# A change to a kernel

A Trainium2 kernel in Tile. Each change is traced through the code before it is run; then its result is given, and at the end why.

## The inputs

From the reference program:

~~~python
D_MODEL = 2048
BATCH = 1
SEQ = 256
DEPTH = 2
DEC_BATCH = 1
DEC_SEQ = 64
PAST_LEN = 512
CHUNK = 64
N_EVEN = (DEPTH + 1) // 2
N_ODD = DEPTH // 2
MLA_HEADS = 8
Q_RANK = 512
KV_RANK = 512
NOPE_DIM = 128
ROPE_DIM = 64
V_DIM = 128
ROPE_THETA = 10000.0
MLA_SCALE = (NOPE_DIM + ROPE_DIM) ** -0.5
MLA_QBLK = 128
MASK_NEG = -1e30
POOL_WINDOWS = (2, 4, 8, 16)
POOL_GROUPS = len(POOL_WINDOWS)
POOL_WIDTH = D_MODEL - MLA_HEADS * V_DIM
POOL_GROUP_DIM = POOL_WIDTH // POOL_GROUPS
POOL_KEEP = max(POOL_WINDOWS) - 1
IN_EVEN = Q_RANK + KV_RANK + ROPE_DIM + POOL_WIDTH
C_HEADS = 16
HEAD_F = 128
HEAD_I = D_MODEL // C_HEADS
C_FDIM = C_HEADS * HEAD_F
C_IDIM = C_HEADS * HEAD_I
IN_ODD = 2 * C_FDIM + 2 * C_IDIM
HGRN_BLK = 32
F_MIN = 1e-30
D_FF = 5632
CONV_W = 3
EPS = 1e-6
kernel_name = "mla_pool_hgrn2_convffn_stream_step"
F32 = jnp.float32
~~~

The reference program's inputs, by name, type and shape:

~~~text
x_prompt: float32 [1, 256, 2048]
x_sample: float32 [1, 64, 2048]
cache_mla_latent: float32 [1, 1, 512, 512]
cache_mla_krope: float32 [1, 1, 512, 64]
state_pool: float32 [1, 1, 15, 1024]
state_hgrn: float32 [1, 1, 16, 128, 128]
state_ffn_conv: float32 [2, 1, 2, 11264]
g_mix: float32 [2, 2048]
g_ffn: float32 [2, 2048]
g_final: float32 [2048]
w_in_a: float32 [1, 2048, 2112]
g_qa: float32 [1, 512]
w_qb: float32 [1, 512, 1536]
g_kva: float32 [1, 512]
w_uk: float32 [1, 512, 8, 128]
w_uv: float32 [1, 512, 8, 128]
w_pool: float32 [1, 4, 256, 256]
pool_scale: float32 [1, 1024]
w_out_a: float32 [1, 2048, 2048]
w_in_c: float32 [1, 2048, 8192]
lb_param: float32 [1, 2048]
g_onorm: float32 [1, 128]
w_out_c: float32 [1, 2048, 2048]
w_up: float32 [2, 2048, 11264]
conv_w: float32 [2, 3, 11264]
conv_b: float32 [2, 11264]
w_down: float32 [2, 5632, 2048]
~~~

## The kernel

This version passes the check below. Parts that the changes do not touch are left out, as marked.

~~~python
import numpy as np
import concourse.bacc as bacc
import concourse.bass as bass
import concourse.tile as tile
from concourse import mybir
from concourse.bass_utils import run_bass_kernel_spmd
F32 = mybir.dt.float32
F32R = mybir.dt.float32r
U8 = mybir.dt.uint8
AF = mybir.ActivationFunctionType
ALU = mybir.AluOpType
AX = mybir.AxisListType
P = 128
D = 2048
KD = D // P
LP, LS = 256, 64
T = LP + LS
PAST = 512
NKEY = T + PAST
DFF = 5632
MFF = DFF // P
QF = 11
NQ = MFF // QF
HEADS = 8
RD = 64
SCALE = (128 + RD) ** -0.5
CHEADS = 16
EPS = 1e-6
F_MIN = 1e-30
WINDOWS = (2, 4, 8, 16)
KEEP = 15
SUB = 8
CH = 8
RAW = 4
AHEAD = 3
NTILES = 6160
V_MIX, V_FFN, V_FIN, V_QA, V_KVA, V_PS, V_LB, V_ON, V_CNT, NV = 0, 32, 64, 80, 84, 88, 96, 112, 113, 129
LEVELS = (1, 2, 4, 8, 16, 32, 64)
class Trunk:
    def __init__(self, nc, tc, io):
        self.nc, self.tc, self.io = nc, tc, io
        self.order = []
        self.uid = 0
        self.pending = []
        self.bgs = []
        self.next_hi = self.next_lo = 0
    def name(self, s="t"):
        self.uid += 1
        return f"{s}{self.uid}"
    def psum(self):
        return self.ps.tile([P, 512], F32, tag="ps", name=self.name("ps"))
    def quad(self, dt=F32):
        return self.qp.tile([P, 4, T], dt, tag="q", name=self.name("q"))
    def tmp(self, tag, shape, dt=F32, bufs=2, pool=None):
        return (pool or self.tp).tile(shape, dt, tag=tag, bufs=bufs, name=self.name(tag))
    def load_chunk(self, c):
        if c * CH >= NTILES:
            return
        t = self.wp.tile([P, CH, P], F32, tag="raw", bufs=RAW, name=self.name("raw"))
        self.nc.sync.dma_start(t, self.io["w"][c].rearrange("p (t m) -> p t m", t=CH))
        self.raw[c] = t
    def split_hi(self, s):
        per = CH // SUB
        c, o = s // per, (s % per) * SUB
        hi = self.wp.tile([P, SUB, P], F32R, tag="whi", bufs=AHEAD + 1, name=self.name("whi"))
        self.nc.scalar.copy(hi, self.raw[c][:, o:o + SUB])
        self.whl[s] = [hi, None]
    def split_lo(self, s):
        per = CH // SUB
        c, o = s // per, (s % per) * SUB
        lo = self.wp.tile([P, SUB, P], F32R, tag="wlo", bufs=AHEAD + 1, name=self.name("wlo"))
        self.nc.vector.tensor_tensor(lo, self.raw[c][:, o:o + SUB], self.whl[s][0].bitcast(F32), op=ALU.subtract)
        self.whl[s][1] = lo
        if o + SUB == CH:
            del self.raw[c]
            self.load_chunk(c + RAW)
    def start_stream(self):
        self.raw, self.whl = {}, {}
        for c in range(RAW):
            self.load_chunk(c)
    def split_ahead(self, hi, lo):
        last = NTILES // SUB - 1
        while self.next_hi <= min(hi, last):
            self.split_hi(self.next_hi)
            self.next_hi += 1
        while self.next_lo <= min(lo, last):
            self.split_lo(self.next_lo)
            self.next_lo += 1
    def next_w(self, key, k, m):
        n = len(self.order)
        self.order.append((key, k, m))
        s, i = divmod(n, SUB)
        if i == 0:
            self.whl.pop(s - 1, None)
            self.split_ahead(s + AHEAD, s + AHEAD - 1)
        if i == 5:
            self.split_ahead(-1, s + AHEAD)
        hi, lo = self.whl[s]
        self.wpos = hi, lo, i
        return hi[:, i], lo[:, i]
    def next_w2(self, key, k, m):
        self.next_w(key, k, m)
        self.next_w(key, k, m + 1)
        hi, lo, i = self.wpos
        assert i % 2 == 1
        return tuple(t[:, i - 1:i + 1].rearrange("p a m -> p (a m)") for t in (hi, lo))
    def later(self, tiles, fn):
        self.pending.append([tiles, fn])
    def flush(self):
        while self.pending:
            todo, self.pending = self.pending, []
            for _, fn in todo:
                fn()
    def tick(self):
        for e in self.pending:
            e[0] -= 1
        due = [e for e in self.pending if e[0] <= 0]
        if due:
            self.pending = [e for e in self.pending if e[0] > 0]
            for e in due:
                e[1]()
        for e in list(self.bgs):
            e[1] -= 1
            if e[1] <= 0:
                self.step_bg(e)
    def add_bg(self, gen, delay):
        self.bgs.append([gen, delay])
    def step_bg(self, e):
        try:
            e[1] = next(e[0])
        except StopIteration:
            self.bgs.remove(e)
    def drain_bg(self):
        while self.bgs:
            self.step_bg(self.bgs[0])
    def mm(self, acc, key, k, m, xs, first, last):
        wh, wl = self.next_w(key, k, m)
        xh, xl = xs
        t = self.nc.tensor
        t.matmul(acc, wh, xh, start=first, stop=False)
        t.matmul(acc, wh, xl, start=False, stop=False)
        t.matmul(acc, wl, xh, start=False, stop=last)
        self.tick()
    def gemm(self, key, ms, ks, xs, evac, first=1, rest=1, tail=0, on_k=None, before=None):
        groups = [ms[:first]]
        i = first
        while i < len(ms):
            groups.append(ms[i:i + rest])
            i += rest
        for gi, g in enumerate(groups):
            accs = [self.psum()[:, :T] for _ in g]
            if gi == 0 and tail:
                steps = [(j, k) for j in range(len(g)) for k in ks[:-tail]]
                steps += [(j, k) for j in range(len(g)) for k in ks[-tail:]]
            else:
                steps = [(j, k) for k in ks for j in range(len(g))]
            for j, k in steps:
                if gi == 0 and on_k is not None and j == 0:
                    on_k(k)
                self.mm(accs[j], key, k, g[j], xs(k), k == ks[0], k == ks[-1])
            if gi == 0 and before is not None:
                before()
            for j, m in enumerate(g):
                evac(m, accs[j])
    def split_scaled(self, hi, lo, src, g, wait=0):
        self.nc.scalar.activation(hi, src, AF.Copy, scale=g)
        self.soon(wait, lambda: self.nc.vector.scalar_tensor_tensor(
            lo, src, g, hi.bitcast(F32), op0=ALU.mult, op1=ALU.subtract))
    def split_plain(self, hi, lo, src, wait=0):
        self.nc.scalar.copy(hi, src)
        self.soon(wait, lambda: self.nc.vector.tensor_tensor(lo, src, hi.bitcast(F32), op=ALU.subtract))
    def soon(self, wait, fn):
        if wait:
            self.later(wait, fn)
        else:
            fn()
    def new_ssq(self):
        return self.cp.tile([P, T], F32, tag="ssq", bufs=2, name=self.name("ssq"))
    def add_sq(self, ssq, src, first, wait=0):
        nc = self.nc
        if first:
            nc.scalar.activation(ssq, src, AF.Square)
        else:
            sq = self.cp.tile([P, T], F32, tag="sq", bufs=2, name=self.name("sq"))
            nc.scalar.activation(sq, src, AF.Square)
            self.soon(wait, lambda: nc.vector.tensor_add(ssq, ssq, sq))
    def std(self, ssq, n):
        p = self.psum()[:, :T]
        self.nc.tensor.matmul(p, self.ones, ssq, start=True, stop=True)
        std = self.cp.tile([P, T], F32, tag="std", bufs=1, name=self.name("std"))
        self.nc.scalar.activation(std, p, AF.Sqrt, bias=self.eps, scale=1.0 / n)
        return std
    def rstd(self, std, tag="rstd", bufs=2):
        r = self.cp.tile([P, T], F32, tag=tag, bufs=bufs, name=self.name(tag))
        self.nc.vector.reciprocal(r, std)
        return r
    def vec(self, i):
        return self.vecs[:, i:i + 1]
    def xt(self, k):
        return self.x[k // 4][:, k % 4]
    def begin_norm(self, gbase):
        self.xh = [self.quad(F32R) for _ in range(4)]
        self.xl = [self.quad(F32R) for _ in range(4)]
        self.ssq = self.new_ssq()
        self.gbase = gbase
    def prep(self, k, wait=2):
        src = self.xt(k)
        self.split_scaled(self.xh[k // 4][:, k % 4], self.xl[k // 4][:, k % 4], src, self.vec(self.gbase + k), wait)
        self.add_sq(self.ssq, src, k == 0, wait)
    def end_norm(self):
        std = self.std(self.ssq, D)
        def end():
            self.r = self.rstd(std)
        self.later(3, end)
    def spread(self, held, evac, start=4, step=4):
        self.later(start, self.end_norm)
        for i, (m, acc) in enumerate(held):
            self.later(start + 7 + step * i, lambda m=m, acc=acc: evac(m, acc))
    def xs(self, k):
        return self.xh[k // 4][:, k % 4], self.xl[k // 4][:, k % 4]
    def add_x(self, m, acc):
        self.nc.vector.tensor_add(self.xt(m), acc, self.xt(m))
    def run(self):
        nc, tc, io = self.nc, self.tc, self.io
        with (
            tc.tile_pool(name="cp", bufs=1) as self.cp,
            tc.tile_pool(name="wp", bufs=1) as self.wp,
            tc.tile_pool(name="qp", bufs=20) as self.qp,
            tc.tile_pool(name="ps", bufs=8, space=bass.MemoryType.PSUM) as self.ps,
        ):
            cp = self.cp
            self.vecs = cp.tile([P, NV], F32, name="vecs")
            nc.scalar.dma_start(self.vecs, io["vecs"])
            self.x = [self.quad() for _ in range(4)]
            nc.scalar.dma_start(self.x[0], io["x"][0])
            self.start_stream()
            for i in range(1, 4):
                nc.scalar.dma_start(self.x[i], io["x"][i])
            self.mats = cp.tile([P, 3, P], F32, name="mats")
            nc.gpsimd.dma_start(self.mats, io["mats"])
            self.ones, self.ident, self.perm = (self.mats[:, i] for i in range(3))
            self.eps = cp.tile([P, 1], F32, name="eps")
            nc.gpsimd.memset(self.eps, EPS)
            self.layer0()
            self.ffn(0, V_MIX + KD)
            self.layer1()
            self.ffn(1, None)
            self.final()
        assert len(self.order) == NTILES, len(self.order)
    def layer0(self):
        nc, tc, io = self.nc, self.tc, self.io
        with tc.tile_pool(name="l0", bufs=1) as self.tp:
            tp = self.tp
            self.latT = tp.tile([P, 4, NKEY], F32, name="latT")
            self.kpe = tp.tile([P, NKEY], F32, name="kpe")
            self.latn = tp.tile([P, 7, 512], F32, name="latn")
            self.rope = tp.tile([P, 2, T], F32, name="rope")
            for dst, src in (
                (self.rope, io["rope"]), (self.latT[:, :, T:], io["latT"]),
                (self.kpe[:, T:], io["kpe"]),
                (self.latn[LS:, 2], io["latn"][LS:, 0]), (self.latn[:, 3:], io["latn"][:, 1:]),
            ):
                nc.gpsimd.dma_start(dst, src)
            with tc.tile_pool(name="l0a", bufs=1) as self.sp:
                ys = self.project()
                self.flush()
            with tc.tile_pool(name="l0b", bufs=1) as self.sp:
                self.attention(ys)
    def project(self):
        nc, io = self.nc, self.io
        poolst = self.sp.tile([P, 8, KEEP], F32, name="poolst")
        poolout = self.sp.tile([P, 8, 2, KEEP], F32, name="poolout")
        nc.gpsimd.dma_start(poolst, io["poolst"])
        self.split_ahead(0, 0)
        self.begin_norm(V_MIX)
        for k in range(3):
            self.prep(k, 0)
        self.split_ahead(1, 1)
        def on_k(k):
            if k + 3 < KD:
                self.prep(k + 3)
        ckv = self.quad()
        st = {}
        def evac_kv(m, acc):
            if m == 0:
                st["ssq"] = self.new_ssq()
            nc.vector.tensor_tensor(ckv[:, m], acc, self.r, op=ALU.mult)
            self.add_sq(st["ssq"], ckv[:, m], m == 0, 2)
        pre = []
        self.gemm("kv", list(range(4)), list(range(KD)), self.xs, lambda m, acc: pre.append((m, acc)), first=4,
                  on_k=on_k)
        self.spread(pre, evac_kv)
        def evac_rope(m, acc):
            kr = self.tmp("kr", [P, T], bufs=1)
            nc.vector.tensor_tensor(kr, acc, self.r, op=ALU.mult)
            self.later(4, lambda: self.rotate(kr, [(self.kpe[:, :T], slice(0, P))]))
            self.later(8, lambda: nc.gpsimd.dma_start(io["o_kpe"], self.kpe[:RD, :T]))
        self.gemm("rope", [0], list(range(KD)), self.xs, evac_rope)
        def lat_std():
            st["std"] = self.std(st["ssq"], 512)
        def lat_norm():
            rkv = self.rstd(st["std"], tag="rkv", bufs=1)
            for m in range(4):
                nc.vector.scalar_tensor_tensor(
                    self.latT[:, m, :T], ckv[:, m], self.vec(V_KVA + m), rkv, op0=ALU.mult, op1=ALU.mult)
            nc.gpsimd.dma_start(io["o_lat"], self.latT[:, :, :T])
            self.lath, self.latl = self.quad(F32R), self.quad(F32R)
            nc.scalar.copy(self.lath[:, :, :LP], self.latT[:, :, :LP])
            self.later(4, lambda: nc.vector.tensor_tensor(
                self.latl[:, :, :LP], self.latT[:, :, :LP], self.lath[:, :, :LP].bitcast(F32), op=ALU.subtract))
        def lat_tr(i, n):
            p = self.psum()
            for m in range(4):
                nc.tensor.transpose(p[:, m * P:(m + 1) * P], self.latT[:, m, i * P:(i + 1) * P], self.ident)
            nc.scalar.copy(self.latn[:n, i], p[:n])
        self.later(16, lat_std)
        self.later(20, lat_norm)
        for i, n in enumerate((P, P, LS)):
            self.later(40 + 4 * i, lambda i=i, n=n: lat_tr(i, n))
        cq = self.quad()
        sq = {}
        def evac_q(m, acc):
            if m == 0:
                sq["ssq"] = self.new_ssq()
                sq["h"], sq["l"] = self.quad(F32R), self.quad(F32R)
            nc.vector.tensor_tensor(cq[:, m], acc, self.r, op=ALU.mult)
            self.add_sq(sq["ssq"], cq[:, m], m == 0, 2)
            self.split_scaled(sq["h"][:, m], sq["l"][:, m], cq[:, m], self.vec(V_QA + m), 2)
        self.gemm("q", list(range(4)), list(range(KD)), self.xs, evac_q)
        def q_std():
            sq["std"] = self.std(sq["ssq"], 512)
        def q_norm():
            self.rq = self.rstd(sq["std"], tag="rq", bufs=1)
        self.later(8, q_std)
        self.later(11, q_norm)
        self.qn = (sq["h"], sq["l"])
        ph = [self.quad(F32R) for _ in range(2)]
        pl = [self.quad(F32R) for _ in range(2)]
        NE = KEEP + LP + KEEP + LS
        def evac_z(m, acc):
            g = m // 2
            w = WINDOWS[g]
            z = self.tmp("z", [P, NE], pool=self.sp)
            nc.gpsimd.memset(z[:, :KEEP], 0.0)
            nc.gpsimd.tensor_copy(z[:, KEEP + LP:2 * KEEP + LP], poolst[:, m])
            nc.vector.tensor_tensor(z[:, KEEP:KEEP + LP], acc[:, :LP], self.r[:, :LP], op=ALU.mult)
            nc.vector.tensor_tensor(z[:, 2 * KEEP + LP:], acc[:, LP:], self.r[:, LP:], op=ALU.mult)
            nc.gpsimd.tensor_copy(poolout[:, m, 0], z[:, LP:LP + KEEP])
            nc.gpsimd.tensor_copy(poolout[:, m, 1], z[:, NE - KEEP:])
            s, h, lo = z, 1, 0
            while h < w:
                n = self.tmp("zs", [P, NE], pool=self.sp)
                nc.vector.tensor_add(n[:, lo + h:], s[:, lo + h:], s[:, lo:NE - h])
                s, lo, h = n, lo + h, 2 * h
            p = self.tmp("p", [P, T], bufs=1, pool=self.sp)
            for a, b, o in ((KEEP, LP, 0), (2 * KEEP + LP, LS, LP)):
                nc.vector.scalar_tensor_tensor(
                    p[:, o:o + b], s[:, a:a + b], 1.0 / w, z[:, a:a + b], op0=ALU.mult, op1=ALU.subtract)
            e = w - 1
            nc.vector.tensor_tensor(p[:, :e], s[:, KEEP:KEEP + e], self.vecs[:, V_CNT:V_CNT + e], op=ALU.mult)
            nc.vector.tensor_tensor(p[:, :e], p[:, :e], z[:, KEEP:KEEP + e], op=ALU.subtract)
            self.split_plain(ph[m // 4][:, m % 4], pl[m // 4][:, m % 4], p, 2)
            if m == 7:
                nc.gpsimd.dma_start(io["o_pool"], poolout)
        self.gemm("z", list(range(8)), list(range(KD)), self.xs, evac_z)
        yh = [self.quad(F32R) for _ in range(2)]
        yl = [self.quad(F32R) for _ in range(2)]
        def evac_p(m, acc):
            self.split_scaled(yh[m // 4][:, m % 4], yl[m // 4][:, m % 4], acc, self.vec(V_PS + m))
# ... lines 370 to 373 left out
        def ys(k):
            k -= 8
            return yh[k // 4][:, k % 4], yl[k // 4][:, k % 4]
# ... lines 377 to 380 left out
        nc.tensor.matmul(p, self.perm, a, start=True, stop=True)
# ... lines 382 to 385 left out
        for dst, rows in outs:
# ... lines 387 to 391 left out
    def attention(self, yp):
        nc, tc, io = self.nc, self.tc, self.io
        def pool_half(a, b, **kw):
            self.gemm("wo_a", list(range(a, b)), list(range(8, 16)), yp, self.add_x, **kw)
        pool_half(0, 6, first=2, tail=2)
# ... lines 397 to 405 left out
        pt = self.sp.tile([P, 11, P], F32, name="pt")
# ... lines 407 to 411 left out
            def evac_n(m, acc):
                q = self.tmp("qn", [P, T], pool=self.sp)
                nc.vector.tensor_tensor(q, acc, self.rq, op=ALU.mult)
                self.split_plain(qt[:, 0, m % 2], qt[:, 1, m % 2], q)
            def evac_r(m, acc):
                kr = self.tmp("kr", [P, T], bufs=1)
                nc.vector.tensor_tensor(kr, acc, self.rq, op=ALU.mult)
                b = bd[j % 2]
                self.later(5, lambda: self.rotate(
                    kr, [(b[0:64, :, 0:64], slice(0, 64)), (b[64:128, :, 64:128], slice(64, 128))]))
# ... lines 422 to 428 left out
                def evac_l(m, acc, hh=hh):
                    dst = ql[m // 2][:, m % 2, :, hh]
                    src = acc.rearrange("p (c q) -> p c q", q=64)
                    if m % 2:
                        nc.scalar.copy(dst, src)
                    else:
                        nc.vector.tensor_copy(dst, src)
# ... lines 436 to 441 left out
            def norm(u, v, o, n):
                if u == 4:
                    nc.vector.tensor_add(v[:, 4:5], v[:, 4:5], v[:, 5:6])
                nc.vector.reciprocal(v[:, 6:7], v[:, 4:5])
                nc.vector.tensor_scalar_mul(pq[:, o:o + n], pq[:, o:o + n], v[:, 6:7])
# ... lines 447 to 486 left out
        def part_e():
            oq = self.quad(F32R).rearrange("p a t -> p (a t)")[:, :1024].rearrange("p (s c) -> p s c", s=2)
            p = self.psum()
            for r in range(4):
                for kt in range(5):
                    nc.tensor.matmul(p[:, r * P:(r + 1) * P], self.latn[:, 2 + kt, r * P:(r + 1) * P],
                                     pt[:, kt if kt < 4 else 10], start=kt == 0, stop=kt == 4)
            self.split_plain(oq[:, 0], oq[:, 1], p)
            return oq.rearrange("p s (r c) -> p s r c", r=4)
# ... lines 496 to 498 left out
            def three(acc, xh, xl, w, r):
                nc.tensor.matmul(acc, xh, w[0], start=r == 0, stop=False)
                nc.tensor.matmul(acc, xl, w[0], start=False, stop=False)
                nc.tensor.matmul(acc, xh, w[1], start=False, stop=r == 3)
# ... lines 503 to 536 left out
        for j in range(4):
            ql = part_a(j + 1) if j < 3 else None
            if j:
                part_g(j - 1, v)
            part_d(pq)
            if j == 0:
                pool_half(12, KD)
            if j < 3:
                pq = part_b(j + 1, ql)
            oq = part_e()
            v = part_f(j, oq)
        ys = lambda k: (yh[k // 4][:, k % 4], yl[k // 4][:, k % 4])
        accs = [self.psum()[:, :T] for _ in range(4)]
        for k in range(6):
# ... lines 551 to 553 left out
        self.begin_norm(V_FFN)
        def evac(m, acc):
            self.add_x(m, acc)
            self.prep(m)
        acc4 = self.psum()[:, :T]
        for k in range(6):
            self.mm(acc4, "wo_a", k, 4, ys(k), k == 0, False)
        for m in range(4):
            for k in (6, 7):
                self.mm(accs[m], "wo_a", k, m, ys(k), False, k == 7)
            evac(m, accs[m])
        for k in (6, 7):
            self.mm(acc4, "wo_a", k, 4, ys(k), False, k == 7)
        evac(4, acc4)
        self.gemm("wo_a", list(range(5, KD)), list(range(8)), ys, evac)
        self.flush()
    def ffn(self, l, next_g):
        nc, tc, io = self.nc, self.tc, self.io
        with tc.tile_pool(name=f"ffn{l}", bufs=1) as self.tp:
            cw = self.tp.tile([P, 2 * MFF, 6], F32, name=self.name("cw"))
            nc.gpsimd.dma_start(cw, io["conv"][l])
            cs = self.tp.tile([P, 2 * MFF, 2, 2], F32, name=self.name("cs"))
            NE = 4 + T
            held = {}
            def conv(m, acc):
                hx = self.tmp("hx", [P, NE], bufs=4)
                nc.gpsimd.memset(hx[:, 0:2], 0.0)
                nc.gpsimd.tensor_copy(hx[:, 2 + LP:4 + LP], cw[:, m, 4:6])
                nc.vector.tensor_tensor(hx[:, 2:2 + LP], acc[:, :LP], self.r[:, :LP], op=ALU.mult)
                nc.vector.tensor_tensor(hx[:, 4 + LP:], acc[:, LP:], self.r[:, LP:], op=ALU.mult)
                nc.gpsimd.tensor_copy(cs[:, m, 0], hx[:, LP:LP + 2])
                nc.gpsimd.tensor_copy(cs[:, m, 1], hx[:, NE - 2:])
                c = self.tmp("c", [P, NE - 2], bufs=4)
                nc.scalar.activation(c, hx[:, 2:], AF.Identity, bias=cw[:, m, 3:4], scale=cw[:, m, 2:3])
                return hx, c
            def taps(m, hx, c):
                nc.vector.scalar_tensor_tensor(c, hx[:, 1:NE - 1], cw[:, m, 1:2], c, op0=ALU.mult, op1=ALU.add)
                nc.vector.scalar_tensor_tensor(c, hx[:, :NE - 2], cw[:, m, 0:1], c, op0=ALU.mult, op1=ALU.add)
            def evac_up(m, acc):
                hx, c = conv(m, acc)
                def rest_a():
                    taps(m, hx, c)
                    s = self.tmp("sa", [P, NE - 2])
                    nc.scalar.activation(s, c, AF.Silu)
                    held[m] = s
                def rest_b(uh=uh, ul=ul):
                    taps(m, hx, c)
                    s = held.pop(m - MFF)
                    u = self.tmp("u", [P, T])
                    nc.vector.tensor_tensor(u[:, :LP], s[:, :LP], c[:, :LP], op=ALU.mult)
                    nc.vector.tensor_tensor(u[:, LP:], s[:, LP + 2:], c[:, LP + 2:], op=ALU.mult)
                    i = (m - MFF) % QF
                    self.split_plain(uh[i // 4][:, i % 4], ul[i // 4][:, i % 4], u, 2)
                self.later(2, rest_a if m < MFF else rest_b)
            for q in range(NQ):
                uh = [self.quad(F32R) for _ in range(3)]
                ul = [self.quad(F32R) for _ in range(3)]
                ms = [m for j in range(QF) for m in (q * QF + j, MFF + q * QF + j)]
                if q == 0:
                    pre = []
                    def hold(m, acc):
                        pre.append((m, acc))
                    self.gemm(f"up{l}", ms[:4], list(range(KD)), self.xs, hold, first=4)
                    self.spread(pre, evac_up)
                    self.gemm(f"up{l}", ms[4:], list(range(KD)), self.xs, evac_up)
                else:
                    self.gemm(f"up{l}", ms, list(range(KD)), self.xs, evac_up)
                last = q == NQ - 1
                if last:
                    nc.gpsimd.dma_start(io["o_conv"][l], cs)
                    if next_g is not None:
                        self.begin_norm(next_g)
                    else:
                        self.ssq = self.new_ssq()
                def evac_down(m, acc):
                    self.add_x(m, acc)
                    if last:
                        if next_g is not None:
                            self.prep(m)
                        else:
                            self.add_sq(self.ssq, self.xt(m), m == 0)
                us = lambda k, q=q: (uh[(k - q * QF) // 4][:, (k - q * QF) % 4],
                                     ul[(k - q * QF) // 4][:, (k - q * QF) % 4])
                self.gemm(f"down{l}", list(range(KD)), list(range(q * QF, (q + 1) * QF)), us, evac_down,
                          first=2, tail=1)
            self.flush()
    def layer1(self):
        nc, tc, io = self.nc, self.tc, self.io
        with tc.tile_pool(name="l1", bufs=1) as self.tp:
            tp = self.tp
            self.masks = tp.tile([P, 8, P], U8, name="masks")
            t = self.tmp("hs", [P, 8, P], bufs=1)
            nc.gpsimd.dma_start(t, io["masks"])
            nc.gpsimd.tensor_copy(self.masks, t)
            self.qz = tp.tile([P, 2, P], F32, name="qz")
            nc.gpsimd.memset(self.qz, 0.0)
            self.vz = tp.tile([P, 2, P], F32, name="vz")
            nc.gpsimd.memset(self.vz, 0.0)
            lbs = tp.tile([P, 4, CHEADS], F32, name="lbs")
            lb, oml = lbs[:, 0], lbs[:, 1]
            e, rs = lbs[:, 2], lbs[:, 3]
            src = self.vecs[:, V_LB:V_LB + CHEADS]
            nc.vector.tensor_sub(e, src, src)
            nc.scalar.activation(e, e, AF.Exp)
            nc.vector.reciprocal(rs, e)
# ... lines 659 to 661 left out
            nc.vector.tensor_scalar(oml, lb, -1.0, 1.0, op0=ALU.mult, op1=ALU.add)
            self.oh = [self.quad(F32R) for _ in range(4)]
            self.ol = [self.quad(F32R) for _ in range(4)]
            cur = {}
            def evac(i, acc):
                pr, kind, hh = i // 8, i % 8 // 2, i % 2
                d = cur[pr]
                n = ("hf", "hq", "hv", "hg")[kind]
                if not hh:
                    d[n] = self.tmp(n, [P, 2 * T], bufs=2 if kind < 2 else 1)
                t = d[n]
                if not hh:
                    nc.vector.tensor_tensor(t[:, :T], acc, self.r, op=ALU.mult)
                    return
                nc.vector.tensor_tensor(t[:, T + LS:], acc[:, :LP], self.r[:, :LP], op=ALU.mult)
                nc.vector.tensor_tensor(t[:, T:T + LS], acc[:, LP:], self.r[:, LP:], op=ALU.mult)
                if kind == 2:
                    return
                s = self.tmp("hs", [P, 2 * T], bufs=1)
                nc.scalar.activation(s, t, AF.Sigmoid)
                def rest_f():
                    k = d["hk"] = self.tmp("hk", [P, 2 * T], bufs=2)
                    for j in range(2):
                        h, c = 2 * pr + j, slice(j * T, (j + 1) * T)
                        nc.vector.tensor_scalar(s[:, c], s[:, c], oml[:, h:h + 1], lb[:, h:h + 1],
                                                op0=ALU.mult, op1=ALU.add)
                    nc.vector.tensor_scalar_max(t, s, F_MIN)
                    nc.vector.tensor_scalar(k, s, -1.0, 1.0, op0=ALU.mult, op1=ALU.add)
                def rest_qg():
                    nc.vector.tensor_tensor(t, t, s, op=ALU.mult)
                self.later(5, rest_qg if kind else rest_f)
            ks = list(range(KD))
            for pr in range(CHEADS // 2):
                cur[pr] = {}
                ms = [8 * pr + i for i in range(8)]
                if pr == 0:
                    pre = []
                    self.gemm("in_c", ms[:4], ks, self.xs, lambda m, acc: pre.append((m, acc)), first=4)
                    self.spread(pre, evac)
                else:
                    self.gemm("in_c", ms[:4], ks, self.xs, evac)
                self.add_bg(self.hgrn(pr, cur[pr]), 32 if pr == 0 else 11)
                self.gemm("in_c", ms[4:], ks, self.xs, evac)
            ys = lambda k: (self.oh[k // 4][:, k % 4], self.ol[k // 4][:, k % 4])
            self.gemm("wo_c", list(range(KD)), list(range(8)), ys, self.add_x)
            self.drain_bg()
            self.begin_norm(V_FFN + KD)
            def evac2(m, acc):
                self.add_x(m, acc)
                self.prep(m)
            self.gemm("wo_c", list(range(KD)), list(range(8, 16)), ys, evac2)
            self.flush()
    def hgrn(self, pr, d):
        nc, io = self.nc, self.io
        NW = 5
        q, k, f = d["hq"], d["hk"], d["hf"]
        s0 = self.tmp("s0", [P, 2, P], bufs=1)
        nc.gpsimd.dma_start(s0, io["s0"][2 * pr:2 * pr + 2].rearrange("h d v -> d h v"))
        at = self.tmp("at", [P, NW, P], bufs=1)
        nc.gpsimd.memset(at, 0.0)
        def win(t, w):
            return t[:, w * P:(w + 1) * P]
        def five(fn):
            a, b = self.psum(), self.psum()
            for w in range(NW):
                fn(a[:, w * P:(w + 1) * P] if w < 4 else b[:, :P], w)
            return a.rearrange("p (w c) -> p w c", c=P), b[:, :P].rearrange("p (w c) -> p w c", c=P)
        def level(skip=None):
            def one(o, w):
                if w != skip:
                    nc.tensor.matmul(o, win(k, w), win(q, w), start=True, stop=True)
            return five(one)
        def place(i, p, skip=None):
            spans = ((0, 4, 0), (4, 5, 1)) if skip is None else ((0, 2, 0), (3, 4, 0), (4, 5, 1))
            for a, b, j in spans:
                src = p[j][:, a:b] if j == 0 else p[j]
                nc.vector.copy_predicated(at[:, a:b], self.masks[:, i:i + 1].to_broadcast([P, b - a, P]), src)
        def turn(src, name):
            dst = self.tmp(name, [P, NW, P], bufs=1)
            a, b = five(lambda o, w: nc.tensor.transpose(o, win(src, w), self.ident))
            nc.scalar.copy(dst[:, :4], a)
            nc.scalar.copy(dst[:, 4:], b)
            return dst
        p = level()
        yield 2
# ... lines 747 to 750 left out
        for i, hb in enumerate(LEVELS):
            p = level(2 if hb == 64 else None)
            yield 2
            nb = 2 * T // (2 * hb)
            qv, kv = (t.rearrange("p (b two h) -> p b two h", two=2, h=hb) for t in (q, k))
            tv = tot.rearrange("p (b two) -> p b two", two=2)
            for a, b in ((0, 2), (3, 5)) if hb == 64 else ((0, nb),):
                qs, kl = qv[:, a:b, 1], kv[:, a:b, 0]
                nc.vector.tensor_tensor(qs, qs, tv[:, a:b, 0:1].to_broadcast([P, b - a, hb]), op=ALU.mult)
                nc.vector.tensor_tensor(kl, kl, tv[:, a:b, 1:2].to_broadcast([P, b - a, hb]), op=ALU.mult)
            nt = self.tmp(f"tot{hb}", [P, nb], bufs=1)
            nc.vector.tensor_tensor(nt, tv[:, :, 0], tv[:, :, 1], op=ALU.mult)
            place(i + 1, p, 2 if hb == 64 else None)
            if hb == 32:
                ts = nt
            tot = nt
            yield 4
        kt = turn(k, "kt")
        nc.gpsimd.tensor_copy(self.qz[:, 0, :LS], q[:, LP:T])
        nc.gpsimd.tensor_copy(self.qz[:, 1, LS:], q[:, T:T + LS])
        yield 2
        vt = turn(d["hv"], "vt")
        yield 2
        nc.gpsimd.tensor_copy(self.vz[:LS, 0], vt[:LS, 2])
        nc.gpsimd.tensor_copy(self.vz[LS:, 1], vt[LS:, 2])
        yield 4
        sa, sb = self.psum(), self.psum()
# ... lines 778 to 783 left out
        so = self.tmp("so", [P, 2, 2, P], bufs=1)
        nc.scalar.copy(s1, sa[:, :2 * P].rearrange("p (j v) -> p j v", v=P))
        yield 2
        for j in range(2):
            nc.vector.scalar_tensor_tensor(so[:, j, 0], s1[:, j], tot[:, 3 * j + 1:3 * j + 2],
                                           sa[:, (2 + j) * P:(3 + j) * P], op0=ALU.mult, op1=ALU.add)
            nc.vector.scalar_tensor_tensor(so[:, j, 1], s0[:, j], ts[:, 4 + j:5 + j],
                                           sb[:, j * P:(j + 1) * P], op0=ALU.mult, op1=ALU.add)
        nc.gpsimd.dma_start(io["o_hgrn"][2 * pr:2 * pr + 2].rearrange("h d a v -> d h a v"), so)
        yield 3
        def out(o, w):
            nc.tensor.matmul(o, at[:, w], vt[:, w], start=True, stop=w in (0, 3))
            if w in (1, 4):
                nc.tensor.matmul(o, win(q, w), s1[:, w // 3], start=False, stop=True)
            if w == 2:
                for j in range(2):
                    nc.tensor.matmul(o, self.qz[:, j], s0[:, j], start=False, stop=j == 1)
# ... lines 801 to 806 left out
        nc.vector.reduce_sum(st[:, 0, :NW], on, axis=AX.X)
        nc.scalar.activation(st[:, 1, :NW], st[:, 0, :NW], AF.Sqrt, bias=self.eps, scale=1.0 / P)
        yield 5
        nc.vector.reciprocal(st[:, 2, :NW], st[:, 1, :NW])
        for o, a, b in ((oa, 0, 4), (ob, 4, 5)):
            nc.vector.tensor_tensor(on[:, a:b], o, st[:, 2, a:b].unsqueeze(2).to_broadcast([P, b - a, P]), op=ALU.mult)
        yield 5
        ya, yb = five(lambda o, w: nc.tensor.transpose(o, on[:, w], self.ident))
        yield 2
        g = d["hg"].rearrange("p (w c) -> p w c", c=P)
        for y, a, b in ((ya, 0, 4), (yb, 4, 5)):
            nc.vector.scalar_tensor_tensor(g[:, a:b], y, self.vec(V_ON), g[:, a:b], op0=ALU.mult, op1=ALU.mult)
        g = d["hg"]
        parts = []
        for j, (c, o, n) in enumerate(((0, 0, T), (T + LS, 0, LP), (T, LP, LS))):
            h = 2 * pr + (j > 0)
            parts.append((self.oh[h // 4][:, h % 4, o:o + n], self.ol[h // 4][:, h % 4, o:o + n], g[:, c:c + n]))
        for hi, lo, src in parts:
            nc.scalar.copy(hi, src)
        yield 3
        for hi, lo, src in parts:
            nc.vector.tensor_tensor(lo, src, hi.bitcast(F32), op=ALU.subtract)
    def final(self):
        nc, io = self.nc, self.io
        r = self.rstd(self.std(self.ssq, D))
        for i in range(4):
            for j in range(4):
                nc.vector.scalar_tensor_tensor(
                    self.x[i][:, j], self.x[i][:, j], self.vec(V_FIN + 4 * i + j), r, op0=ALU.mult, op1=ALU.mult)
            nc.sync.dma_start(io["o_y"][i], self.x[i])
def constants():
    mats = np.zeros((P, 3, P), np.float32)
    mats[:, 0] = 1.0
    mats[:, 1] = np.eye(P, dtype=np.float32)
    for o in range(P):
        mats[o // 64 * 64 + (o % 64 + 32) % 64, 2, o] = 1.0
    inv = (10000.0 ** (-np.arange(0, RD, 2) / RD)).astype(np.float32)
    pos = np.concatenate([np.arange(LP), PAST + np.arange(LS)]).astype(np.float32)
    ang = (pos[:, None] * inv[None, :]).astype(np.float64)
    c, s = np.cos(ang).astype(np.float32).T, np.sin(ang).astype(np.float32).T
    rope = np.stack([np.concatenate([c, c, c, c]), np.concatenate([-s, s, -s, s])], axis=1)
    a = np.arange(P)
    masks = np.zeros((P, 8, P), np.float32)
    masks[:, 0] = np.eye(P)
    for i, hb in enumerate(LEVELS):
        sb, tb = a[:, None] // hb, a[None, :] // hb
        masks[:, i + 1] = (sb % 2 == 0) & (tb == sb + 1)
    return mats, np.ascontiguousarray(rope), masks
def columns(v):
    return np.asarray(v, np.float32).reshape(-1, P).T
def kernel(x_prompt, x_sample, cache_mla_latent, cache_mla_krope, state_pool, state_hgrn, state_ffn_conv,
           g_mix, g_ffn, g_final, w_in_a, g_qa, w_qb, g_kva, w_uk, w_uv, w_pool, pool_scale, w_out_a,
           w_in_c, lb_param, g_onorm, w_out_c, w_up, conv_w, conv_b, w_down):
    A = np.asarray
    mats, rope, masks = constants()
    xT = np.concatenate([A(x_prompt)[0], A(x_sample)[0]]).T
    cl, ck = A(cache_mla_latent)[0, 0], A(cache_mla_krope)[0, 0]
# ... lines 864 to 869 left out
    mat = {
        "q": wi[:, :512], "kv": wi[:, 512:1024], "rope": np.concatenate([wi[:, 1024:1088]] * 2, axis=1),
        "z": wi[:, 1088:],
        "qb": np.concatenate([wq[:, :, :128].reshape(512, -1), wq[:, :, 128:].reshape(512, -1)], axis=1),
# ... lines 874 to 882 left out
    for l in range(2):
        mat[f"up{l}"], mat[f"down{l}"] = A(w_up)[l], A(w_down)[l]
    vecs = np.concatenate([
        columns(A(g_mix)), columns(A(g_ffn)), columns(g_final), columns(A(g_qa)[0]), columns(A(g_kva)[0]),
        columns(A(pool_scale)[0]), columns(A(lb_param)[0]), columns(A(g_onorm)[0]),
# ... lines 888 to 891 left out
    ins = {
        "x": xT.reshape(4, 4, P, T).transpose(0, 2, 1, 3),
        "vecs": vecs, "mats": mats, "rope": rope, "masks": masks,
        "poolst": sp.T.reshape(8, P, KEEP).transpose(1, 0, 2),
        "latT": cl.T.reshape(4, P, PAST).transpose(1, 0, 2),
        "kpe": np.concatenate([ck.T, ck.T]),
        "latn": latn.reshape(5, P, 512).transpose(1, 0, 2),
        "conv": conv.reshape(2, 6, 2 * MFF, P).transpose(0, 3, 2, 1),
        "s0": A(state_hgrn)[0, 0],
    }
    outs = {
        "o_y": (4, P, 4, T), "o_lat": (P, 4, T), "o_kpe": (RD, T), "o_pool": (P, 8, 2, KEEP),
        "o_conv": (2, P, 2 * MFF, 2, 2), "o_hgrn": (CHEADS, P, 2, P),
    }
    nc = bacc.Bacc("TRN2", target_bir_lowering=False, num_devices=1)
    ins = {n: np.ascontiguousarray(a) for n, a in ins.items()}
    io = {n: nc.dram_tensor(n, a.shape, mybir.dt.from_np(a.dtype), kind="ExternalInput").ap() for n, a in ins.items()}
    io["w"] = nc.dram_tensor("w", (NTILES // CH, P, CH * P), F32, kind="ExternalInput").ap()
    for n, s in outs.items():
        io[n] = nc.dram_tensor(n, s, F32, kind="ExternalOutput").ap()
# ... lines 912 to 926 left out
    C = np.ascontiguousarray
# ... lines 928 to 935 left out
~~~

## The check

Each version is built for the chip and then run in the instruction-level simulator with its race detector on. The run must end, and the outputs must be finite and agree with the reference within bounds. A version can fail by a data race, a semaphore race, a deadlock, NaN or inf, wrong values, a read of memory that it has not written, or a refusal by the build. The simulator fills memory that was never written with NaN and refuses most reads of bytes that still belong to an earlier tile. Tile gives a tile its slot at its first write; tiles of one tag take their slots in the order in which the code first writes them, while other ready work may be reordered; a deadlock over slots is found when the kernel is built.

## Change 1, to the kernel above

~~~diff
--- before.py
+++ after.py
@@ -59,6 +59,9 @@
         t = self.wp.tile([P, CH, P], F32, tag="raw", bufs=RAW, name=self.name("raw"))
         self.nc.sync.dma_start(t, self.io["w"][c].rearrange("p (t m) -> p t m", t=CH))
         self.raw[c] = t
+    def warm(self, func):
+        t = self.cp.tile([P, 1], F32, tag="warm", bufs=1, name=self.name("warm"))
+        self.nc.scalar.activation(t, self.eps, func)
     def split_hi(self, s):
         per = CH // SUB
         c, o = s // per, (s % per) * SUB
@@ -74,10 +77,6 @@
         if o + SUB == CH:
             del self.raw[c]
             self.load_chunk(c + RAW)
-    def start_stream(self):
-        self.raw, self.whl = {}, {}
-        for c in range(RAW):
-            self.load_chunk(c)
     def split_ahead(self, hi, lo):
         last = NTILES // SUB - 1
         while self.next_hi <= min(hi, last):
@@ -212,10 +211,9 @@
         def end():
             self.r = self.rstd(std)
         self.later(3, end)
-    def spread(self, held, evac, start=4, step=4):
-        self.later(start, self.end_norm)
+    def spread(self, held, evac, start, step):
         for i, (m, acc) in enumerate(held):
-            self.later(start + 7 + step * i, lambda m=m, acc=acc: evac(m, acc))
+            self.later(start + step * i, lambda m=m, acc=acc: evac(m, acc))
     def xs(self, k):
         return self.xh[k // 4][:, k % 4], self.xl[k // 4][:, k % 4]
     def add_x(self, m, acc):
@@ -229,18 +227,27 @@
             tc.tile_pool(name="ps", bufs=8, space=bass.MemoryType.PSUM) as self.ps,
         ):
             cp = self.cp
-            self.vecs = cp.tile([P, NV], F32, name="vecs")
-            nc.scalar.dma_start(self.vecs, io["vecs"])
-            self.x = [self.quad() for _ in range(4)]
-            nc.scalar.dma_start(self.x[0], io["x"][0])
-            self.start_stream()
-            for i in range(1, 4):
-                nc.scalar.dma_start(self.x[i], io["x"][i])
-            self.mats = cp.tile([P, 3, P], F32, name="mats")
-            nc.gpsimd.dma_start(self.mats, io["mats"])
-            self.ones, self.ident, self.perm = (self.mats[:, i] for i in range(3))
             self.eps = cp.tile([P, 1], F32, name="eps")
             nc.gpsimd.memset(self.eps, EPS)
+            self.warm(AF.Sqrt)
+            self.vecs = cp.tile([P, NV], F32, name="vecs")
+            self.x = [self.quad() for _ in range(4)]
+            self.raw, self.whl = {}, {}
+            nc.gpsimd.dma_start(self.vecs, io["vecs"])
+            self.first = []
+            for i in range(2):
+                t = self.wp.tile([P, CH, P], F32, tag="raw", bufs=RAW, name=self.name("raw"))
+                src = io["w"][0].rearrange("p (t m) -> p t m", t=CH)
+                nc.sync.dma_start(t[:, :CH // 2], src[:, i * CH // 2:(i + 1) * CH // 2])
+                self.first.append(t)
+                nc.sync.dma_start(self.x[0][:, i], io["x"][0, :, i])
+            for k in range(2, 4):
+                nc.sync.dma_start(self.x[0][:, k], io["x"][0, :, k])
+            self.load_chunk(1)
+            nc.sync.dma_start(self.x[1], io["x"][1])
+            self.load_chunk(2)
+            self.mats = cp.tile([P, 3, P], F32, name="mats")
+            self.ones, self.ident, self.perm = (self.mats[:, i] for i in range(3))
             self.layer0()
             self.ffn(0, V_MIX + KD)
             self.layer1()
@@ -255,12 +262,11 @@
             self.kpe = tp.tile([P, NKEY], F32, name="kpe")
             self.latn = tp.tile([P, 7, 512], F32, name="latn")
             self.rope = tp.tile([P, 2, T], F32, name="rope")
-            for dst, src in (
-                (self.rope, io["rope"]), (self.latT[:, :, T:], io["latT"]),
+            self.misc = (
+                (self.latT[:, :, T:], io["latT"]),
                 (self.kpe[:, T:], io["kpe"]),
                 (self.latn[LS:, 2], io["latn"][LS:, 0]), (self.latn[:, 3:], io["latn"][:, 1:]),
-            ):
-                nc.gpsimd.dma_start(dst, src)
+            )
             with tc.tile_pool(name="l0a", bufs=1) as self.sp:
                 ys = self.project()
                 self.flush()
@@ -270,12 +276,27 @@
         nc, io = self.nc, self.io
         poolst = self.sp.tile([P, 8, KEEP], F32, name="poolst")
         poolout = self.sp.tile([P, 8, 2, KEEP], F32, name="poolout")
-        nc.gpsimd.dma_start(poolst, io["poolst"])
-        self.split_ahead(0, 0)
+        def load_misc():
+            for dst, src in (*self.misc, (poolst, io["poolst"])):
+                nc.sync.dma_start(dst, src)
+        self.later(50, load_misc)
         self.begin_norm(V_MIX)
-        for k in range(3):
+        hi = self.wp.tile([P, SUB, P], F32R, tag="whi", bufs=AHEAD + 1, name="whi_first")
+        lo = self.wp.tile([P, SUB, P], F32R, tag="wlo", bufs=AHEAD + 1, name="wlo_first")
+        self.whl[0] = [hi, lo]
+        self.next_hi = self.next_lo = 1
+        for k in range(2):
+            c = slice(k * SUB // 2, (k + 1) * SUB // 2)
+            raw = self.first[k][:, :SUB // 2]
+            nc.scalar.copy(hi[:, c], raw)
             self.prep(k, 0)
+            nc.vector.tensor_tensor(lo[:, c], raw, hi[:, c].bitcast(F32), op=ALU.subtract)
+            self.load_chunk(RAW - 1 + k)
+            nc.sync.dma_start(self.x[2 + k], io["x"][2 + k])
+        nc.sync.dma_start(self.mats, io["mats"])
+        nc.sync.dma_start(self.rope, io["rope"])
         self.split_ahead(1, 1)
+        self.prep(2, 0)
         def on_k(k):
             if k + 3 < KD:
                 self.prep(k + 3)
@@ -289,7 +310,8 @@
         pre = []
         self.gemm("kv", list(range(4)), list(range(KD)), self.xs, lambda m, acc: pre.append((m, acc)), first=4,
                   on_k=on_k)
-        self.spread(pre, evac_kv)
+        self.later(2, self.end_norm)
+        self.spread(pre, evac_kv, 9, 4)
         def evac_rope(m, acc):
             kr = self.tmp("kr", [P, T], bufs=1)
             nc.vector.tensor_tensor(kr, acc, self.r, op=ALU.mult)
@@ -604,7 +626,7 @@
                     nc.vector.tensor_tensor(u[:, LP:], s[:, LP + 2:], c[:, LP + 2:], op=ALU.mult)
                     i = (m - MFF) % QF
                     self.split_plain(uh[i // 4][:, i % 4], ul[i // 4][:, i % 4], u, 2)
-                self.later(2, rest_a if m < MFF else rest_b)
+                self.later(3, rest_a if m < MFF else rest_b)
             for q in range(NQ):
                 uh = [self.quad(F32R) for _ in range(3)]
                 ul = [self.quad(F32R) for _ in range(3)]
@@ -613,8 +635,9 @@
                     pre = []
                     def hold(m, acc):
                         pre.append((m, acc))
+                    self.later(26, self.end_norm)
                     self.gemm(f"up{l}", ms[:4], list(range(KD)), self.xs, hold, first=4)
-                    self.spread(pre, evac_up)
+                    self.spread(pre, evac_up, 1, 6)
                     self.gemm(f"up{l}", ms[4:], list(range(KD)), self.xs, evac_up)
                 else:
                     self.gemm(f"up{l}", ms, list(range(KD)), self.xs, evac_up)
@@ -625,6 +648,7 @@
                         self.begin_norm(next_g)
                     else:
                         self.ssq = self.new_ssq()
+                        self.later(40, lambda: self.warm(AF.Sqrt))
                 def evac_down(m, acc):
                     self.add_x(m, acc)
                     if last:
@@ -696,11 +720,12 @@
                 ms = [8 * pr + i for i in range(8)]
                 if pr == 0:
                     pre = []
+                    self.later(26, self.end_norm)
                     self.gemm("in_c", ms[:4], ks, self.xs, lambda m, acc: pre.append((m, acc)), first=4)
-                    self.spread(pre, evac)
+                    self.spread(pre, evac, 1, 6)
                 else:
                     self.gemm("in_c", ms[:4], ks, self.xs, evac)
-                self.add_bg(self.hgrn(pr, cur[pr]), 32 if pr == 0 else 11)
+                self.add_bg(self.hgrn(pr, cur[pr]), 34 if pr == 0 else 11)
                 self.gemm("in_c", ms[4:], ks, self.xs, evac)
             ys = lambda k: (self.oh[k // 4][:, k % 4], self.ol[k // 4][:, k % 4])
             self.gemm("wo_c", list(range(KD)), list(range(8)), ys, self.add_x)
@@ -829,11 +854,19 @@
     def final(self):
         nc, io = self.nc, self.io
         r = self.rstd(self.std(self.ssq, D))
-        for i in range(4):
-            for j in range(4):
-                nc.vector.scalar_tensor_tensor(
-                    self.x[i][:, j], self.x[i][:, j], self.vec(V_FIN + 4 * i + j), r, op0=ALU.mult, op1=ALU.mult)
-            nc.sync.dma_start(io["o_y"][i], self.x[i])
+        for k in range(KD):
+            i, j = divmod(k, 4)
+            nc.vector.scalar_tensor_tensor(
+                self.x[i][:, j], self.x[i][:, j], self.vec(V_FIN + k), r, op0=ALU.mult, op1=ALU.mult)
+            if k == 0:
+                nc.sync.dma_start(io["o_y"][0, :, 0], self.x[0][:, 0])
+            elif k % 2 == 0:
+                eng = nc.scalar if k % 4 == 0 else nc.sync
+                for c in ((k - 1, k),) if j else ((k - 1,), (k,)):
+                    ii, jj = divmod(c[0], 4)
+                    eng.dma_start(io["o_y"][ii, :, jj:jj + len(c)], self.x[ii][:, jj:jj + len(c)])
+            elif k == KD - 1:
+                nc.sync.dma_start(io["o_y"][i, :, j], self.x[i][:, j])
 def constants():
     mats = np.zeros((P, 3, P), np.float32)
     mats[:, 0] = 1.0
~~~

### Trace

1. The hunks in order.
- `warm` added: tag `warm`, [P,1], one buffer in `cp`, written by ScalarE.
- `start_stream` removed.
- `spread` no longer schedules `end_norm`, and its delays are now arguments without defaults.
- Start of `run`: eps and warm come first, vecs load on gpsimd, chunk 0 loads as two half tiles of tag `raw`, x pieces go on sync, and the mats DMA moves.
- `layer0`: the DMA list becomes `self.misc`.
- `project`: `load_misc` runs at tick 50; slot 0 of `whi`/`wlo` is built by hand; x[2], x[3], mats and rope load on sync.
- kv: `later(2, self.end_norm)` and spread 9,4.
- `ffn`: rest delay 3, `later(26, self.end_norm)`, spread 1,6, and a warm at 40.
- `layer1`: the same end_norm and spread, with hgrn delay 34.
- `final`: output DMAs split over two queues.

2. Does every chunk still arrive under its name? The raw tiles in first-write order are first[0], first[1], c1, c2, which fill the four slots. In the loop, `self.load_chunk(RAW - 1 + k)` gives c3 for k=0 and c4 for k=1. `split_ahead(1, 1)` runs `split_hi(1)`, then `split_lo(1)`, which deletes raw[1] and loads c = 1+4 = 5. At n=0, `next_w` calls `split_ahead(3, 2)`: hi 2 and 3, lo 2, then load c6. So c1..c6 are each loaded once, and the pattern c+4 continues to 769, where `c * CH >= NTILES` (770*8 = 6160) returns. Chunk 0 is needed only by stream slot 0, and `self.next_hi = self.next_lo = 1` skips it.

3. Are the halves of chunk 0 placed right? Half i reads `src[:, i * CH // 2:(i + 1) * CH // 2]`: columns 0:4 and 4:8, into `t[:, :4]` each time. The consumer reads `self.first[k][:, :SUB // 2]`, which is exactly the written half, and fills hi[:, 0:4] then hi[:, 4:8]. The unwritten half of each raw tile is never read. hi and lo are whole before the first matmul in the code. hi is F32R written by `scalar.copy` from F32, and lo is a two-input VectorE subtract of SBUF operands, the same operand kinds as in `split_hi` and `split_lo`.

4. Can the sync queue lock up, now that slot-waiting loads stand in front of x, mats and rope? The order is w0a, x00, w0b, x01, x02, x03, c1, x1, c2, then c3, x2, c4, x3, mats, rope, c5. c3 waits for the readers of first[0]: the ACT copy and the DVE subtract. The subtract follows prep(0)'s VectorE subtract, which needs x[0][:,0] (earlier on sync) and vecs (gpsimd queue). c4 waits for first[1]'s readers, with prep(1) needing x[0][:,1], also earlier. c5 waits for hi 1 and lo 1, which need c1, again earlier. Nothing ahead of a blocked load needs x2, x3, mats or rope. prep(2) follows in code and needs x[0][:,2], loaded early. Each wait points backwards, so no cycle forms. `self.first` keeps Python references, but `pre` in `project` likewise keeps PSUM tiles past their reuse, and Tile's releases depend on accessors.

5. Tags `whi`/`wlo`: four buffers hold first, 1, 2, 3 (lo 3 comes at i==5). The fifth hi, number 4, is written at s=1, after slot 0's eight weights were consumed in code. The x quads are now first written in the order x0, x1 (in `run`), then xh0, xl0, then x2, x3 and so on: twelve quads of twenty, so no wait arises there.

6. Who writes the moved operands before their first read? vecs: DMA'd before prep(0). eps: memset before `warm`. mats: traced before the kv gemm; the first use is `self.ones` in `std`, at tick 2 after kv. rope: traced before any `rotate` call, the earliest being scheduled from `evac_rope`. x[2] is first read by prep(8) in on_k(5), after its DMA in the code; x[1] by prep(4) in on_k(1). `load_misc` runs at tick 50 of the 64-tick kv gemm. It writes latT[:, :, T:], kpe[:, T:], latn rows from 64 of index 2, latn 3.. and poolst. The visible project writers touch latT[:, :, :T], kpe[:, :T] and latn[:n, i], disjoint from these; the transposes of `lat_tr` at i=2 read latT columns 256:384, past T = 320, but they are traced after `load_misc`; poolst is read in `evac_z`, much later. All are plain F32 copies, so the sync queue may carry them.

7. Is `self.r` set before each use? For kv, prep(15) comes at on_k(12), step 48, with its add two ticks later, so ssq is whole. end_norm fires at tick 2 of rope and r is set at tick 5. evac_kv runs at 9, 13, 17, 21, and evac_rope after tick 16. `lat_std` is at 16 ticks after rope; the last kv square adds at 21+2 = 23, which is tick 7 after rope. In `ffn` and `layer1`, end_norm fires at tick 26 of a 64-tick gemm and r is set at 29, while the held accumulators are evacuated after 64. Was ssq complete by then? attention, `ffn` and `layer1` all end in `self.flush()`, which runs the deferred `tensor_add`s. No later use of the old r is pending after those flushes.

8. PSUM in that window: four accumulators plus the std bank is five of eight. std's matmul has its own tile, so its `start=True` cannot clear the bits of the open groups: the Trainium skill's PSUM page confines the clearing to one bank and the quadrants written. In ffn the next groups take banks six and seven by tick 16, and the eighth at 32; the held tiles are read out by tick 19.

9. ffn rings with delay 3 and spread 1,6. evac m=0 at 1, rest_a at 4; m=44 at 7, rest_b at 10 pops held[0]; m=1 at 13, rest at 16; m=2 evac after 16, rest_a at 19; m=45 at 19, rest_b at 22. Is held[1] still alive at 22? `sa` has two buffers: sa0 read at 10, sa1 written at 16, sa2 at 19 taking sa0's slot. sa1 stays until 22. A third live one would need m=3, evacuated at 48, and sa2 is read at 35. `hx` and `c` never exceed four live. At the last group, rest_b is at tick 3 of down and lo at tick 5; the k=10 operand is read first at tick 21 owing to `tail=1`. Written in time.

10. layer1, pair 0: evacs at 1, 7, 13, 19. rest_f is at 12 and creates d["hk"]; rest_qg for hq is at 24; hgrn starts at 34 and finds `d["hq"], d["hk"], d["hf"]`. `hs` has one buffer: used 7 to 12, then 19 to 24, then 64 to 69. hgrn's visible yields sum to 72, so hg (finished at 69) is read well after, beyond tick 100. Pair 1 starts at 64+64+11 = 139, a gap of 105. Parts of hgrn are left out; a shift of two ticks is all that reaches them.

11. warm: the second write comes at tick 40 of the 176-tick down gemm; it reuses the single slot behind the first writer. Nobody reads the tile, so its value cannot matter, and sqrt(1e-6) is finite. Growth is one [P,1] tile; the space total cannot be formed.

12. `final` by hand: k=0 sends 0; k=2 sends 1:3; k=4 sends (0,3) and (1,0) on scalar; k=6 sends (1, 1:3); k=8 sends 7 and 8; k=10 sends 9,10; k=12 sends 11 and 12; k=14 sends 13,14; k=15 sends 15. Sixteen columns, each once, each after its VectorE write in the code, with Tile supplying the semaphore. The destinations are disjoint, so two queues cannot race.

13. Weighing: no place led to a failure. The riskiest new access is the reload of the half-chunk slots by c3 and c4 ahead of x2 and x3 on sync. It is closed by the split reading only `self.first[k][:, :SUB // 2]` and by prep(0) and prep(1) needing only x[0]. What remains is the unseen parts and builder space. The forecast is a pass.

Verdict before the run: it passes the check (chance of passing: 89 in 100).

### Result

The version passed the check.

## Why change 1 passed

A near version read memory that it had not written, or went out of bounds:

~~~text
RuntimeError: Attempt to read data for sbuf tensor hq1924_13820 (id: 1609) accessed memory that's potentially conflicting with
  - latn_102 (line 263, 
~~~

From that version to this one (the hunks that bear on the fault; 7 others are left out):

~~~diff
--- before.py
+++ after.py
@@ -215,8 +212,7 @@
             self.r = self.rstd(std)
         self.later(3, end)
-    def spread(self, held, evac, start=4, step=8):
-        self.later(start, self.end_norm)
+    def spread(self, held, evac, start, step):
         for i, (m, acc) in enumerate(held):
-            self.later(start + 7 + step * i, lambda m=m, acc=acc: evac(m, acc))
+            self.later(start + step * i, lambda m=m, acc=acc: evac(m, acc))
     def xs(self, k):
         return self.xh[k // 4][:, k % 4], self.xl[k // 4][:, k % 4]
@@ -718,9 +721,10 @@
                 if pr == 0:
                     pre = []
+                    self.later(26, self.end_norm)
                     self.gemm("in_c", ms[:4], ks, self.xs, lambda m, acc: pre.append((m, acc)), first=4)
-                    self.spread(pre, evac)
+                    self.spread(pre, evac, 1, 6)
                 else:
                     self.gemm("in_c", ms[:4], ks, self.xs, evac)
-                self.add_bg(self.hgrn(pr, cur[pr]), 32 if pr == 0 else 11)
+                self.add_bg(self.hgrn(pr, cur[pr]), 34 if pr == 0 else 11)
                 self.gemm("in_c", ms[4:], ks, self.xs, evac)
             ys = lambda k: (self.oh[k // 4][:, k % 4], self.ol[k // 4][:, k % 4])
~~~

The place most easily broken is pair 0 in `layer1`: `hgrn` is started by a tick count, and nothing but that count puts its reads of `hq` after the writes. The code decides this: Tile orders accesses as they are traced, so a read traced before its write gets whatever the slot holds.

Here `self.spread(pre, evac, 1, 6)` evacuates at ticks 1, 7, 13 and 19. `hq` gets its second half at 19, and `rest_qg` multiplies it at 24. `self.add_bg(self.hgrn(pr, cur[pr]), 34 if pr == 0 else 11)` starts the reader at 34.

In the near version `spread` had `start=4, step=8` with `start + 7 + step * i`, giving 11, 19, 27 and 35, while `hgrn` started at 32. `hk` was ready at 24. `hq` columns from T = 320 on were not written until 35, and the gating would follow at 40. The first `level()` reads `win(q, w)`; its w = 2 window already spans columns 256 to 383.

The message shows an `hq` tile read over bytes belonging to `latn`, a layer 0 tile. That this is pair 0's first `level()` is likely; the message does not name the instruction. The kernel before the change had step 4: evacuations at 11, 15, 19 and 23, gating at 28, reader at 32.

On a chip. No chip run of this version is shown, and a pass in the simulator leaves that open.

The trace in hindsight. Step 10 decided it: "rest_qg for hq is at 24; hgrn starts at 34" is the margin the near version lacked. The recount agrees: visible yields 72, pair 1 at 139, hg finished at 69, down gemm 176 ticks, last chunk 769.

Step 10 also rested on left-out lines of `hgrn`, and step 4 on Tile's release rule for the retained `self.first` tiles. The pass settles both for the simulator, along with the sync queue order and the unformed space total. Step 13 ranked the half-chunk slots as riskiest; the near version's fault lay in the tick margin instead.

To carry over. When a change alters the delays or step of deferred evacuations, recompute the tick of the last deferred write of each tile, here `hq`, and compare it with the tick at which the background generator first reads that tile.
